# A change to a kernel

A Trainium2 kernel in raw Bass. Each change is traced through the code before it is run; then its result is given, and at the end why.

## The inputs

From the reference program:

~~~python
D_MODEL = 1024
BATCH = 1
SEQ = 512
DEPTH = 2
N_MEM = 256
D_MIX = D_MODEL
D_RWKV = D_MIX // 2
RW_HEAD = 64
RW_HEADS = D_RWKV // RW_HEAD
RW_W_RANK = 64
RW_A_RANK = 64
RW_G_RANK = 128
RW_V_RANK = 32
RW_SPLITS = [D_RWKV, 2 * D_RWKV, 3 * D_RWKV, 3 * D_RWKV + RW_W_RANK, 3 * D_RWKV + RW_W_RANK + RW_A_RANK]
RW_COLS = 3 * D_RWKV + RW_W_RANK + RW_A_RANK + RW_G_RANK
D_S5 = D_MIX - D_RWKV
S5_CH = 16
S5_GROUPS = D_S5 // S5_CH
S5_STATE = 64
D_IN = RW_COLS + D_S5
XA_HEADS = 4
XA_HEAD = D_MODEL // XA_HEADS
PEER_HEADS = 8
PEER_NKEYS = 128
PEER_N = PEER_NKEYS * PEER_NKEYS
PEER_DQ = 256
PEER_DHALF = PEER_DQ // 2
PEER_TOPK = 16
PEER_BLOCK = 128
RMS_EPS = 1e-6
GN_EPS = 64e-5
kernel_name = 'hybrid_rwkv7_s5_peer_memxattn'
~~~

The reference program's inputs, by name, type and shape:

~~~text
x: float32 [1, 512, 1024]
mem: float32 [1, 256, 1024]
norm_mix: float32 [2, 1024]
w_in: float32 [2, 1024, 2304]
rw_mu: float32 [2, 1792]
rw_w0: float32 [2, 512]
rw_w2: float32 [2, 64, 512]
rw_a0: float32 [2, 512]
rw_a2: float32 [2, 64, 512]
rw_g2: float32 [2, 128, 512]
rw_kk: float32 [2, 512]
rw_ka: float32 [2, 512]
rw_rk: float32 [2, 8, 64]
rw_v0: float32 [1, 512]
rw_v1: float32 [1, 1024, 32]
rw_v2: float32 [1, 32, 512]
rw_lnx_g: float32 [2, 512]
rw_lnx_b: float32 [2, 512]
s5_a_re: float32 [2, 32, 64]
s5_a_im: float32 [2, 32, 64]
s5_log_dt: float32 [2, 32]
s5_b_re: float32 [2, 32, 64, 16]
s5_b_im: float32 [2, 32, 64, 16]
s5_c_re: float32 [2, 32, 16, 64]
s5_c_im: float32 [2, 32, 16, 64]
s5_d: float32 [2, 512]
s5_glu_w: float32 [2, 512, 512]
s5_glu_b: float32 [2, 512]
s5_out_g: float32 [2, 512]
w_out: float32 [2, 1024, 1024]
norm_xa: float32 [2, 1024]
norm_mem: float32 [2, 1024]
xa_wq: float32 [2, 1024, 1024]
xa_wk: float32 [2, 1024, 1024]
xa_wv: float32 [2, 1024, 1024]
xa_wo: float32 [2, 1024, 1024]
norm_ffn: float32 [2, 1024]
peer_wq: float32 [2, 1024, 2048]
peer_keys: float32 [2, 8, 2, 128, 128]
peer_u: float32 [2, 16384, 1024]
peer_v: float32 [2, 16384, 1024]
norm_final: float32 [1024]
~~~

## The kernel

This version passes the check below. Parts that the changes do not touch are left out, as marked.

~~~python
import math
from contextlib import ExitStack
import concourse.bass as bass
from concourse import mybir
F32 = mybir.dt.float32
BF16 = mybir.dt.bfloat16
F32R = mybir.dt.float32r
ALU = mybir.AluOpType
ACT = mybir.ActivationFunctionType
AX = mybir.AxisListType
P = 128
D = 1024
KD = D // P
T = 512
DEPTH = 2
N_MEM = 256
D_HALF = 512
KH = D_HALF // P
RW_TILES = 14
IN_TILES = 18
HEADS, HEAD = 8, 64
CH = 64
NCH = T // CH
TB = T // P
S5_PAIRS = 16
S5_C = 16
SC = 8
SN = T // SC
XA_HEADS, XA_HEAD = 4, 256
PH, NKEY, TOPK = 8, 128, 16
HALF_KEYS = NKEY // 2
RMS_EPS, GN_EPS = 1e-6, 64e-5
# ... lines 33 to 47 left out
        self.sem, self.base, self.n = sem, 0, 0
    def at(self, n):
        return self.base + n
# ... lines 51 to 54 left out
        self.nc, self.ctx, self.dram, self.known = nc, ctx, dram, {}
        self.c, self.made = {}, 0
        self.xT = self.vec = self.vectors = None
# ... lines 58 to 73 left out
    def link(ins):
        s.n += 1
        ins.then_inc(s.sem, 1)
        engine.wait_ge(s.sem, s.n)
# ... lines 78 to 91 left out
        link(pool.affine_select(out=wide[:, k, :], in_=hm, compare_op=ALU.is_gt if strict else ALU.is_ge,
                                fill=0.0, base=0, pattern=[[1, P]], channel_multiplier=-1))
        both(c["gram_mask"][:, k, :], wide[:, k, :])
    link(pool.affine_select(out=wide[:, 0, :], in_=hm, compare_op=ALU.is_gt, fill=0.0, base=0,
                            pattern=[[-1, P]], channel_multiplier=1))
# ... lines 97 to 104 left out
        link(pool.affine_select(out=o[:, :, 1, :], in_=o[:, :, 1, :], compare_op=ALU.is_ge, fill=0.0,
                                base=0, pattern=[[-2 * b, P // (2 * b)], [0, b]], channel_multiplier=1))
        link(pool.affine_select(out=o[:, :, 1, :], in_=o[:, :, 1, :], compare_op=ALU.is_gt, fill=0.0,
                                base=b, pattern=[[2 * b, P // (2 * b)], [0, b]], channel_multiplier=-1))
# ... lines 109 to 113 left out
    link(pool.affine_select(out=ev, in_=ev, compare_op=ALU.not_equal, fill=1.0, base=-1,
                            pattern=[[-2, P // 2], [0, 1]], channel_multiplier=1))
# ... lines 116 to 118 left out
    squared, summed, meaned, rooted = (pg.counts(f"norm_{n}") for n in ("squared", "summed", "meaned", "rooted"))
# ... lines 120 to 124 left out
        root, rstd = (ctx.enter_context(pg.sbuf(n, [P, T], F32)) for n in ("final_root", "final_rstd"))
        ps = [ctx.enter_context(pg.psum(f"final_ps{b}", [P, T // 2], F32)) for b in range(2)]
        halves = [slice(h * T // 2, (h + 1) * T // 2) for h in range(2)]
# ... lines 128 to 179 left out
    at = VEC[name] + k
# ... lines 181 to 192 left out
        self.high, self.low = (pg.placed(f"{name}_x_{n}", [P, KD, T], F32R, at) for n, at in (("high", high), ("low", low)))
# ... lines 194 to 198 left out
def vec(pg, name):
    n = {"mu": RW_TILES}.get(name, KD if name.startswith("norm") else KH)
    return pg.vec[:, VEC[name]:VEC[name] + n]
def mixer(pg, layer):
    nc, dram = pg.nc, pg.dram
    def buf(own, name, shape):
        return own.enter_context(pg.sbuf(name, shape, F32))
    with ExitStack() as whole:
        mixT = buf(whole, "mixT", [P, KD, T])
        with ExitStack() as rw:
# ... lines 209 to 212 left out
            with ExitStack() as inner:
# ... lines 214 to 219 left out
                e_in = [m[n][:, :, :].rearrange("p t n -> p (t n)").rearrange("p (g a n) -> p g a n", g=4, a=2)
                        for n in ("kk", "lw", "cum", "v")]
                taps = m["ar"][:, :, :, :, :].rearrange("p t b a n -> p (t b a n)").rearrange("p (t k n) -> p t k n", t=4, n=P)
                u_by_step = m["rk"][:, 1].rearrange("p t n -> p (t n)").rearrange("p (t g n) -> p t g n", t=KH, g=4)
# ... lines 224 to 226 left out
                s_sum = buf(inner, "s5_sum", [P, 4, 4, 2, SN])
            rounded = {n: rw.enter_context(pg.sbuf(f"{n}_rounded", sh, F32R)) for n, sh in shared.items()}
            buf(rw, "states_kept", [P, 2, NCH, KH, HEAD])
            rounded["sum"] = rw.enter_context(pg.sbuf("sum_rounded", [P, KH, T], F32R))
            st["both"] = states
# ... lines 232 to 238 stand in the diff
    lw, cum, e, av, kk = (m[n] for n in ("lw", "cum", "e", "av", "kk"))
    rT, kT, gate, uT = rk[:, 0], rk[:, 1], mixT[:, 0:KH, :], mixT[:, KH:KD, :]
    p_end = m["p_end"]
    squared, summed, meaned, rooted = (pg.counts(f"norm_{n}") for n in ("squared", "summed", "meaned", "rooted"))
# ... lines 243 to 248 left out
    small_loaded, squashed, cleared = pg.counts("lora_loaded"), pg.counts("lora_squashed"), pg.counts("cleared")
    low, low_taken = pg.counts("lora_summed"), pg.counts("lora_taken")
    v1_summed, v1_taken, v2_summed, v2_taken = (pg.counts(n) for n in ("v1_summed", "v1_taken", "v2_summed", "v2_taken"))
    first_loaded, first_stored = pg.counts("v_first_loaded"), pg.counts("v_first_stored")
    kk_made, kk_squared, kk_summed, kk_rooted = (pg.counts(n) for n in ("kk_made", "heads_squared", "heads_summed", "heads_rooted"))
    kk_turned, kk_widened, kk_spread, kk_scaled = pg.counts("turned"), pg.counts("heads_widened"), pg.counts("spread"), pg.counts("kk_scaled")
# ... lines 255 to 257 left out
             [wag[:, i, :] for i in range(2)]
# ... lines 259 to 265 stand in the diff
        buf("in_x_room", [P, KD, T])
        raw = [buf(f"in_w{b}", [P, D]) for b in range(IN_RAW)]
        wh, wl = ([buf(f"in_w_{n}{b}", [P, D], F32R) for b in range(IN_SPLIT)] for n in ("high", "low"))
        raw_of = lambda j: first["raw"][j] if j < 2 else raw[j % IN_RAW]
# ... lines 270 to 285 stand in the diff
            def load(j):
# ... lines 287 to 291 left out
            sp.dma_start(wa[0:64], dram["w2"][layer]).then_inc(small_loaded.sem, 16)
            sp.dma_start(wa[64:128], dram["a2"][layer]).then_inc(small_loaded.sem, 16)
# ... lines 294 to 300 stand in the diff
                    sp.dma_start(dram["xa_k"][1][:, k0:k1, :], pg.k_out[:, k0:k1, :]).then_inc(k_stored.sem, 16)
                for l in range(DEPTH):
                    own = slice(l * S5_PAIRS, (l + 1) * S5_PAIRS)
# ... lines 304 to 310 left out
            if layer == 0:
# ... lines 312 to 314 left out
                sp.wait_ge(k_stored.sem, k_stored.at(16 * len(K_PARTS)))
# ... lines 316 to 321 stand in the diff
        @block.tensor
        def _(pe):
            def tile(j):
# ... lines 325 to 327 left out
                for n, k in enumerate(PLANE_ORDER):
# ... lines 329 to 333 left out
                    w = slice(k * P, (k + 1) * P)
# ... lines 335 to 352 stand in the diff
                    pe.wait_ge(small_loaded.sem, small_loaded.at(16 * small))
                if j in LORA_AFTER:
# ... lines 355 to 377 stand in the diff
                    pe.wait_ge(v1_taken.sem, v1_taken.at(1))
                    for t in (0, 1) if j == 11 else (2, 3):
                        if t >= 2:
                            pe.wait_ge(v2_taken.sem, v2_taken.at(t - 1))
                        pe.matmul(ps[(4, 7)[t % 2]][:, :], v2[:, t * P:(t + 1) * P], vl[:, :], start=True, stop=True) \
# ... lines 383 to 390 left out
        def _(act):
            def high(j):
# ... lines 393 to 395 left out
                    act.wait_ge(loaded[j % IN_RAW].sem, loaded[j % IN_RAW].at(16 * ((j - 2) // IN_RAW + 1)))
# ... lines 397 to 417 stand in the diff
                act.wait_ge(squares_added.sem, squares_added.at(n - 2))
# ... lines 419 to 421 left out
            act.activation(root, rstd, ACT.Sqrt).then_inc(rooted.sem, 1)
            for j in range(IN_TILES):
                if j + IN_SPLIT < IN_TILES:
                    high(j + IN_SPLIT)
                if j == 2:
                    act.wait_ge(shifted.sem, shifted.at(2))
                    act.activation(wag[:, 1, :], wag[:, 1, :], ACT.Sigmoid)
                    act.activation(wag[0:64, 0, :], wag[0:64, 0, :], ACT.Tanh).then_inc(squashed.sem, 1)
                if j in LORA_AFTER:
                    take_lora(j - 3, LORA_AFTER[j])
                if j in (5, 6):
                    for t in (2 * (j - 5), 2 * (j - 5) + 1):
                        act.wait_ge(kk_made.sem, kk_made.at(t + 1))
                        act.activation(kk_sq[:, t, :], kk[:, t, :], ACT.Square).then_inc(kk_squared.sem, 1)
                if j == 7:
                    act.wait_ge(logs_made.sem, logs_made.at(1))
                    act.activation(lw[:, :, :], lw[:, :, :], ACT.Exp, scale=DECAY_SCALE).then_inc(exps_made.sem, 1)
# ... lines 439 to 449 stand in the diff
                    act.wait_ge(b_made.sem, b_made.at(1))
                    for t in (0, 1) if j == 12 else (2, 3):
                        act.wait_ge(v2_summed.sem, v2_summed.at(t + 1))
                        act.activation(av[:, t, :], ps[(4, 7)[t % 2]][:, :], ACT.Sigmoid, bias=vec(pg, "v0")[:, t:t + 1]) \
                            .then_inc(v2_taken.sem, 1)
        @block.vector
        def _(dve):
# ... lines 457 to 508 left out
            dve.tensor_scalar(rstd, ps[7][:, :], 1.0 / D, RMS_EPS, ALU.mult, ALU.add).then_inc(meaned.sem, 1)
            if layer:
                dve.wait_ge(small_loaded.sem, small_loaded.at(16 * small))
                dve.tensor_tensor(v1[:, :, :], v1[:, :, :], gain.rearrange("p (k a) -> p k a", a=1).to_broadcast([P, KD, 32]), ALU.mult) \
                    .then_inc(v1_scaled.sem, 1)
            dve.wait_ge(rooted.sem, rooted.at(1))
            link(dve.reciprocal(rstd, root))
            dve.wait_ge(cleared.sem, cleared.at(1))
            for j in range(IN_TILES):
# ... lines 518 to 522 left out
                if 2 <= j < 6:
                    t = j - 2
# ... lines 525 to 531 stand in the diff
                        last = dve.tensor_tensor_scan(cum[:, t, :], pg.c["chunk_keep"][:, :], lw[:, t, :], 0.0, ALU.mult, ALU.add)
# ... lines 533 to 539 stand in the diff
                    dve.wait_ge(low_taken.sem, low_taken.at(12))
                    for t in range(KH):
                        last = dve.tensor_scalar(ka[:, t, :], av[:, t, :], -1.0, vec(pg, "ka")[:, t:t + 1], ALU.add, ALU.mult)
                    link(last)
# ... lines 544 to 551 stand in the diff
                    receive((2, 3))
                if j == 10:
                    for t in range(KH):
                        dve.wait_ge(kk_spread.sem, kk_spread.at(t + 1))
                        last = dve.tensor_tensor(kk[:, t, :], kk[:, t, :], wide[t][:, :], ALU.mult)
# ... lines 557 to 586 left out
                if j == 16:
                    dve.wait_ge(rk_summed.sem, rk_summed.at(1))
                    for t in range(KH):
                        last = dve.tensor_tensor(e[:, t, :], wide[t][:, :], v[:, t, :], ALU.mult)
                    link(last)
# ... lines 592 to 598 stand in the diff
    for s, n in ((v1_summed, 1), (v1_taken, 1), (v2_summed, KH), (v2_taken, KH), (first_loaded, 16)) if layer else \
# ... lines 600 to 618 left out
def rwkv_chunks(pg, layer, r, st, ps, e_in, first_taps, uT, u_by_step):
# ... lines 620 to 624 left out
    taps_loaded = pg.counts("s5_taps_loaded")
    with ExitStack() as ctx:
        def buf(name, shape):
            return [ctx.enter_context(pg.sbuf(f"{name}{s}", shape, F32)) for s in range(SEATS)]
        tok = buf("tok", [P, 2, 5, P])
        gram = buf("gram", [P, 4, 4, CH])
        low, inner = (buf(n, [P, 4, CH]) for n in ("low", "inner"))
# ... lines 632 to 634 left out
        halves = [(h, slice(64 * h, 64 * h + 64)) for h in range(2)]
# ... lines 636 to 803 left out
                        dve.tensor_tensor(st["rq"][:, p, tb * P:(tb + 1) * P].rearrange("p (c n) -> p c n", c=2), ends[:, :, q, 1, :],
                                          r["ar"][:, p, tb, 1, :].rearrange("p (c n) -> p c n", c=2), ALU.add)
# ... lines 806 to 852 left out
HALF_TILES = [("glu", i) for i in range(4)] + [("first", i) for i in range(7)] + [("second", i) for i in range(7)] + \
# ... lines 854 to 856 left out
MAP_PIECES = [(part, k0) for part in (1, 0) for k0 in (0, SC // 2)]
def mixer_tail(pg, layer, m, st, banks, e_in, u_by_step, s_sum, taps, rounded, mixT):
    nc, dram = pg.nc, pg.dram
    y, rq, hh, bonus = st["y"], st["rq"], st["hh"], m["e"]
# ... lines 861 to 867 left out
    squared, var_summed, varied, rooted = (pg.counts(n) for n in ("heads_squared", "heads_summed", "gn_varied", "heads_rooted"))
    turned, widened, spread, spread_taken = (pg.counts(n) for n in ("turned", "heads_widened", "spread", "gn_spread_taken"))
    in_loaded = [pg.counts(f"s5_in_loaded{t}") for t in range(4)]
    s_in, s_taken = pg.counts("s5_in_summed"), pg.counts("s5_in_taken")
    turns_loaded, taps_loaded = pg.counts("s5_loaded"), pg.counts("s5_taps_loaded")
    map_loaded, map_made = [pg.counts(f"s5_map_loaded{b}") for b in range(2)], pg.counts("s5_map_made")
    x_made, y_in, skipped, cleared = (pg.counts(n) for n in ("s5_states_made", "s5_y_summed", "s5_skipped", "cleared"))
# ... lines 875 to 884 left out
    with ExitStack() as ctx:
        def buf(name, shape, dt=F32):
# ... lines 887 to 898 stand in the diff
        both = rounded["ar"][:, :, :, :, :].rearrange("p t b a n -> p (t b a n)").rearrange("p (a t n) -> p a t n", a=2, n=T)
# ... lines 900 to 913 stand in the diff
        @block.sync
        def _(sp):
            def load(j):
                kind, i = HALF_TILES[j]
# ... lines 918 to 922 left out
            sp.wait_ge(taps_loaded.sem, taps_loaded.at(16))
            sp.dma_start(taps[:, 2:4], dram["s5_taps"][layer][:, 2:4]).then_inc(taps_loaded.sem, 16)
            sp.dma_start(taps[:, 0], dram["s5_taps"][layer][:, 0]).then_inc(taps_loaded.sem, 16)
            sp.dma_start(turns[:, :, :, :], dram["s5_turns"][layer]).then_inc(turns_loaded.sem, 16)
            for n in range(len(MAP_PIECES)):
                part, k0 = MAP_PIECES[n]
                if n >= 2:
                    sp.wait_ge(map_made.sem, map_made.at(n - 1))
                sp.dma_start(packed[n % 2][:, :, :, :], dram["s5_g"][layer][:, part, k0:k0 + SC // 2]).then_inc(map_loaded[n % 2].sem, 16)
# ... lines 932 to 934 left out
            for j in range(NHALF, len(HALF_TILES)):
                load(j)
                if j == 13:
                    sp.wait_ge(out_summed.sem, out_summed.at(1))
# ... lines 939 to 944 stand in the diff
            def taps_of(some):
                for j in some:
                    t, k = j // SC, j % SC
                    pe.matmul(yps[t][:, k:SC, :], taps[:, t, k, :], u8[:, t, 0:SC - k, :],
                              start=(k == 0), stop=False, skip_group_check=True)
            def half_tile(j, k0=0, k1=KH):
                kind, i = HALF_TILES[j]
# ... lines 952 to 965 left out
            halves = [(h, slice(64 * h, 64 * h + 64)) for h in range(2)]
            def s5_in(some):
                for j in some:
                    t, g, part = j // 8, j // 2 % 4, j % 2
                    if g == part == 0:
# ... lines 971 to 978 stand in the diff
                if n >= 2:
                    pe.wait_ge(stepped.sem, stepped.at(n - 1))
                for p in range(KH):
                    for h, hs in halves:
                        last = pe.matmul(step_ps[hs, p, :], st["f"][hs, n, p, :], hh[hs, n - 1, p, :], start=True, stop=True)
# ... lines 984 to 987 left out
            pe.wait_ge(taps_loaded.sem, taps_loaded.at(48))
            taps_of(range(2 * SC, 3 * SC))
            for t in range(KH):
                pe.wait_ge(s_taken.sem, s_taken.at(t + 1))
                for n in range(1, NCH):
                    for h, hs in halves:
                        last = pe.matmul(at_front[t][hs, n * CH:(n + 1) * CH], hh[hs, n - 1, t, :],
                                         rq[hs, t, n * CH:(n + 1) * CH], start=True, stop=True)
                last.then_inc(y_summed.sem, 1)
            taps_of(range(3 * SC, 3 * SC + 4))
            for t in range(KH):
                pe.wait_ge(y_added.sem, y_added.at(t + 1))
# ... lines 1000 to 1013 stand in the diff
                        q, rows = 4 * t + g, slice(32 * g, 32 * g + 32)
                        last = pe.matmul(yps[t][rows, k, :], out_map[part][:, k, q, :], x[:, part, q, 0:SN],
# ... lines 1016 to 1029 stand in the diff
            s5_out(3, 0)
            pe.wait_ge(x_made.sem, x_made.at(2))
            for t in range(KH):
                s5_out(t, 1).then_inc(y_in.sem, 1)
# ... lines 1034 to 1040 left out
            for j in range(4, 8):
                pe.wait_ge(skipped.sem, skipped.at(j - 3))
# ... lines 1043 to 1052 left out
        def _(act):
# ... lines 1054 to 1067 left out
            def widen(n):
                part, k0 = MAP_PIECES[n]
                act.wait_ge(map_loaded[n % 2].sem, map_loaded[n % 2].at(16 * (n // 2 + 1)))
                for h in range(2):
# ... lines 1072 to 1077 stand in the diff
            for g in range(4):
                act.activation(s_sum[:, :, g].rearrange("p t a n -> p t (a n)"), in_ps[g][:, :].rearrange("p (t n) -> p t n", n=P),
                               ACT.Copy).then_inc(s_taken.sem, 1)
# ... lines 1081 to 1085 left out
            for t in range(KH):
# ... lines 1087 to 1097 stand in the diff
                act.wait_ge(glu_high.sem, glu_high.at(2 * t + 1))
                split_high(act, rhs["glu"][0][:, t, :], yT[:, t, :]).then_inc(glu_high.sem, 1)
            for i in range(KH):
# ... lines 1101 to 1104 left out
                act.activation(glu[:, i, :], place["glu"][i][:, :], ACT.Sigmoid, bias=vec(pg, "glu_b")[:, i:i + 1]).then_inc(gated.sem, 1)
# ... lines 1106 to 1112 left out
            act.activation(rstd[:, :], rstd[:, :], ACT.Sqrt).then_inc(out_rooted.sem, 1)
# ... lines 1114 to 1124 left out
        def _(dve):
            link = linker(dve, vec_step)
            def low(j):
# ... lines 1128 to 1133 left out
            def turn(j):
                q = slice(8 * (j % 2), 8 * (j % 2) + 8)
                pairs = s_sum[:, :, :, :, :].rearrange("p t g a n -> p (t g) a n")[:, q]
                out, part, by = ((tmp[:, 0], 0, rotr), (tmp[:, 1], 1, roti), (sc[:, 0], 0, roti), (sc[:, 1], 1, rotr))[j // 2]
# ... lines 1138 to 1141 left out
            dve.wait_ge(turns_loaded.sem, turns_loaded.at(16))
# ... lines 1143 to 1145 left out
            for t in range(KH):
                dve.wait_ge(y_summed.sem, y_summed.at(t + 1))
                dve.tensor_tensor(y[:, t, CH:T], y[:, t, CH:T], at_front[t][:, CH:T], ALU.add).then_inc(y_added.sem, 1)
# ... lines 1149 to 1159 left out
            scan = lambda part: dve.tensor_tensor_scan(pairs(sc[:, part]), pairs(keep), pairs(rot[:, part]), 0.0, ALU.mult, ALU.add)
            scan(0)
# ... lines 1162 to 1171 stand in the diff
            dve.tensor_tensor(x[:, 1, :, 1:SN + 1], rot[:, 0], rot[:, 1], ALU.add).then_inc(x_made.sem, 1)
            for t in range(KH):
                dve.wait_ge(spread.sem, spread.at(t + 1))
                last = dve.scalar_tensor_tensor(out=y[:, t, :], in0=y[:, t, :], scalar=vec(pg, "lnx_g")[:, t:t + 1],
# ... lines 1176 to 1179 left out
            for t in range(KH):
                dve.wait_ge(y_in.sem, y_in.at(t + 1))
                dve.scalar_tensor_tensor(out=yT[:, t, :], in0=uT[:, t, :], scalar=vec(pg, "s5_d")[:, t:t + 1], in1=ps[4 + t][:, :],
                                         op0=ALU.mult, op1=ALU.add).then_inc(skipped.sem, 1)
# ... lines 1184 to 1221 left out
            def take(j):
                i = HALF_TILES[j][1]
                dve.wait_ge(summed.sem, summed.at(j + 1))
                dve.tensor_tensor(pg.xT[:, i, :], pg.xT[:, i, :], place["second"][i][:, :], ALU.add).then_inc(taken.sem, 1)
# ... lines 1226 to 1244 left out
            take(seconds[7])
# ... lines 1246 to 1252 stand in the diff
        s.passed(n)
    for j in range(len(HALF_TILES)):
        loaded[j % NHALF].passed(16)
SMALL = 24
RING = 4
KGROUPS = {"b": ((0, 4), (4, 8)), "c": ((0, 3), (3, 6), (6, 9))}
PROLOGUE_TILES = [(x, l, i) for x, l in (("k", 0), ("v", 0), ("v", 1), ("k", 1)) for i in range(KD)]
# ... lines 1260 to 1263 left out
def prologue(pg):
    nc, c, dram = pg.nc, pg.c, pg.dram
    LQ = DEPTH * S5_PAIRS
    basics_made, made, cleared, taps_cleared = (pg.counts(n) for n in ("basics_made", "constants_made", "cleared", "taps_cleared"))
    pool_step, vec_step = pg.counts("pool_step"), pg.counts("vec_step")
    vec_loaded, small_loaded, raw_loaded = pg.counts("vectors_loaded"), pg.counts("s5_small_loaded"), pg.counts("s5_loaded")
# ... lines 1270 to 1272 left out
    squared, summed, meaned, rooted = (pg.counts(f"norm_{n}") for n in ("squared", "summed", "meaned", "rooted"))
# ... lines 1274 to 1287 left out
    with ExitStack() as ctx:
        def buf(name, shape):
            return ctx.enter_context(pg.sbuf(name, shape, F32))
# ... lines 1291 to 1295 left out
        root, rstd = buf("mem_root", [P, N_MEM]), buf("mem_rstd", [P, N_MEM])
# ... lines 1297 to 1299 left out
        small = buf("s5_small", [P, SMALL, LQ])
# ... lines 1301 to 1306 left out
        both = buf("s5_both", [P, 2, 4, S5_PAIRS, 16])
# ... lines 1308 to 1325 left out
            sp.dma_start(pg.vectors[:, :, :], dram["vec"].rearrange("l p n -> p l n")).then_inc(vec_loaded.sem, 16)
# ... lines 1327 to 1362 left out
                    sp.dma_start(pg.xT[:, k:k + 2, :], dram["xT"][:, k:k + 2, :]).then_inc(x_loaded.sem, 16)
# ... lines 1364 to 1727 left out
            split_low(dve, ahead_tile["low"][:, :], ahead_tile["raw"][0][:, :], ahead_tile["high"][:, :]).then_inc(low_made.sem, 1)
# ... lines 1729 to 1746 left out
XA_RING, XA_OWN = 3, 4
XA_UNITS = [(hd, tb) for hd in range(XA_HEADS) for tb in range(TB)]
def cross_attention(pg, layer):
    nc, dram = pg.nc, pg.dram
# ... lines 1751 to 1758 left out
    squared, squares_summed, meaned, rooted = (pg.counts(f"norm_{n}") for n in ("squared", "summed", "meaned", "rooted"))
# ... lines 1760 to 1764 left out
        def buf(name, shape, offset, dt=F32):
            return pg.placed(name, shape, dt, offset)
        v, kT, qT = buf("xa_v", [P, 2, D], 41376), buf("xa_k", [P, KD, N_MEM], 49568), buf("xa_q", [P, KD, T], 57760)
        ahead, after = pg.to_xa, pg.to_peer
# ... lines 1769 to 1772 left out
        probT, rstd, root = buf("xa_probT", [P, 2, 2, T], 90528), buf("xa_rstd", [P, T], 188960), buf("xa_root", [P, T], 191008)
        prob, stats = buf("xa_prob", [P, 2, N_MEM], 193056), buf("xa_stats", [P, 3, units], 195104)
        ps = [ctx.enter_context(pg.psum(f"xa_ps{b}", [P, T], F32)) for b in range(8)]
# ... lines 1776 to 2023 left out
RAWQ = 4
# ... lines 2025 to 2042 left out
DOWN = list(range(NKEY - KEPT, NKEY)) + list(range(NKEY - KEPT))
# ... lines 2044 to 2058 left out
STREAM = stream_order()
UPS = len(STREAM)
# ... lines 2061 to 2077 left out
    onehots_made, spread, gates_taken = pg.counts("onehots_made"), pg.counts("spread"), pg.counts("gates_taken")
# ... lines 2079 to 2083 left out
    squared, meaned, rooted, squares_summed = (pg.counts(f"norm_{n}") for n in ("squared", "meaned", "rooted", "summed"))
# ... lines 2085 to 2087 left out
    after, follows = pg.to_front, layer + 1 < DEPTH
# ... lines 2089 to 2096 left out
        def buf(name, shape, dt=F32, own=ctx):
            return own.enter_context(pg.sbuf(name, shape, dt))
# ... lines 2099 to 2109 left out
        row = [buf(f"row{b}", [P, D]) for b in range(NROW)]
# ... lines 2111 to 2141 left out
        ps = [ctx.enter_context(pg.psum(f"peer_ps{b}", [P, T], F32)) for b in range(KD)]
# ... lines 2143 to 2315 left out
                pe.matmul(ps[k][:, TD:T], own_sum[:, k * P:(k + 1) * P], pg.c["ident"][:, :], start=True, stop=True).then_inc(own_turned.sem, 1)
# ... lines 2317 to 2662 left out
                split_low(dve, ahead_tile["low"][:, :], ahead_tile["raw"][0][:, :], ahead_tile["high"][:, :]).then_inc(low_made.sem, 1)
# ... lines 2664 to 2697 left out
def build(nc, dram, out):
    with ExitStack() as ctx:
        def keep(name, shape, dt=F32):
            return ctx.enter_context(nc.sbuf_tensor(name, shape, dt))
        pg = Program(nc, ctx, dram)
        pg.xT = keep("xT", [P, KD, T])
        pg.vectors = keep("vec", [P, DEPTH, NVEC])
# ... lines 2705 to 2708 left out
        pg.to_front = Ahead(pg, "front", 212960, 143904, (115232, 117280), 113184)
        for high, low, raw1, of in ((45472, 61856, 57760, 0), (45472, 49568, 53664, 1)):
            pg.front_tile.append({"raw": [pg.placed(f"front_tile{of}_w{b}", [P, D], F32, at) for b, at in ((0, 41376), (1, raw1))],
                                  "high": pg.placed(f"front_tile{of}_high", [P, D], F32R, high),
                                  "low": pg.placed(f"front_tile{of}_low", [P, D], F32R, low)})
        pg.rot, pg.keep = pg.placed("s5_rot", [P, 2, DEPTH * S5_PAIRS, SN], F32, 70176), pg.placed("s5_keep", [P, DEPTH * S5_PAIRS, SN], F32, 86560)
        pg.k_out = pg.placed("mem_sq", [P, KD, N_MEM], F32, 49568)
        prologue(pg)
        pg.to_xa = Ahead(pg, "xa", 207648, 143904, (224032,), 226080)
        pg.to_peer = Ahead(pg, "peer", 212960, 196576, (147680,), 145632)
        pg.xa_tile = [pg.placed(f"xa_first_{n}", [P, D], dt, at)
                      for n, dt, at in (("w", F32, 176672), ("high", F32R, 168480), ("low", F32R, 172576))]
        pg.peer_tiles = [pg.placed(f"peer_tile{b}", [P, D], F32, 74144 + b * 4096) for b in range(NRAW)]
        pg.peer_split = [pg.placed(f"peer_tile_{n}", [P, D], F32R, at) for n, at in (("high", 86432), ("low", 98720))]
        for layer in range(DEPTH):
# ... lines 2724 to 2776 left out
    dram, sent = {}, {}
# ... lines 2778 to 2780 left out
        dram[name] = nc.dram_tensor(f"in_{name}", v.shape, mybir.dt.from_np(v.dtype), kind="ExternalInput").ap()
# ... lines 2782 to 2786 left out
        dram[name] = nc.dram_tensor(name, shape, F32, kind="Internal").ap()
# ... lines 2788 to 2791 left out
~~~

## The check

Each version is built for the chip and then run in the instruction-level simulator with its race detector on. The run must end, and the outputs must be finite and agree with the reference within bounds. A version can fail by a data race, a semaphore race, a deadlock, NaN or inf, wrong values, a read of memory that it has not written, or a refusal by the build. The simulator fills memory that was never written with NaN and refuses most reads of bytes that still belong to an earlier tile.

## Change 1, to the kernel above

~~~diff
--- before.py
+++ after.py
@@ -232,7 +232,14 @@
             mixer_tail(pg, layer, m, st, banks, e_in, u_by_step, s_sum, taps, rounded, mixT)
 IN_ORDER = (12, 13, 4, 5, 6, 7, 0, 1, 2, 3, 8, 9, 10, 11, 14, 15, 16, 17)
 IN_RAW, IN_SPLIT, IN_ZB = 3, 3, 3
-LORA_AFTER = {3: "w", 4: "a", 5: "g"}
+LORA_AFTER = {3: (("w", 0), ("a", 0), ("w", 1), ("a", 1)), 4: (("w", 2), ("a", 2), ("w", 3), ("a", 3)),
+              5: tuple(("g", t) for t in range(4))}
+def head_rows(act, pg, out):
+    for tb in range(TB):
+        rows = slice(32 * tb, 32 * tb + 32)
+        own = pg.c["ident"][rows, 32 * tb:32 * tb + 2 * KH].rearrange("p (h a) -> p h a", a=1)
+        last = act.activation(out[rows, :].rearrange("p (h n) -> p h n", n=HEAD), own.to_broadcast([32, 2 * KH, HEAD]), ACT.Copy)
+    return last
 def front(pg, layer, m):
     nc, dram = pg.nc, pg.dram
     mixT, v, rk, wag, ar = m["mixT"], m["v"], m["rk"], m["wag"], m["ar"]
@@ -259,7 +266,7 @@
     gain, mu = vec(pg, "norm_mix"), vec(pg, "mu")
     ahead, first, ready = pg.to_front, pg.front_tile[layer], READY[layer]
     place = lambda j: (2, 3, 0, 1)[j] if j < 4 else j % 2
-    small = 3 + 2 * (layer > 0)
+    small = 3 + 5 * (layer > 0)
     with ExitStack() as ctx:
         def buf(name, shape, dt=F32):
             return ctx.enter_context(pg.sbuf(name, shape, dt))
@@ -270,16 +277,17 @@
         high_of = lambda j: wh[j % IN_SPLIT] if j else first["high"]
         low_of = lambda j: wl[j % IN_SPLIT] if j else first["low"]
         zb = [buf(f"zb{b}", [P, T + 1]) for b in range(IN_ZB)]
-        turned = buf("kk_root", [P, TB, 2 * KH])
+        turned, pick = buf("kk_root", [P, P]), buf("kk_pick", [P, 62])
         root, rstd = v[:, 0, :], buf("in_rstd", [P, T])[:, :]
         scratch = ar[:, :, :, :, :].rearrange("p t b a n -> p (t b a n)").rearrange("p (x t n) -> p x t n", x=2, n=T)
         kk_sq, ka = scratch[:, 0], scratch[:, 1]
         wa, g2 = scratch[:, 1, 0, :], scratch[:, 1, 1, :]
         if layer:
-            v1, v2, vl = buf("v1", [P, KD, 32]), buf("v2", [32, T]), buf("vl", [32, T])
+            v1, v2, vl = buf("v1", [P, KD, 32]), buf("v2", [P, T]), buf("vl", [P, T])
         ps = [ctx.enter_context(pg.psum(f"front_ps{b}", [P, T], F32)) for b in range(8)]
         wide = [ps[b] for b in (2, 3, 5, 6)]
-        sums = ps[4][:, 0:TB * 2 * KH].rearrange("p (b h) -> p b h", b=TB)
+        lora_ps = wide
+        sums = ps[4][:, 0:P]
         block = ctx.enter_context(nc.Block())
         @block.sync
         def _(sp):
@@ -294,7 +302,8 @@
             sp.dma_start(g2, dram["g2"][layer]).then_inc(small_loaded.sem, 16)
             if layer:
                 sp.dma_start(v1[:, :, :], dram["v1"][layer - 1]).then_inc(small_loaded.sem, 16)
-                sp.dma_start(v2[:, :], dram["v2"][layer - 1]).then_inc(small_loaded.sem, 16)
+                for c in range(4):
+                    sp.dma_start(v2[32 * c:32 * c + 32, :], dram["v2"][layer - 1]).then_inc(small_loaded.sem, 16)
             load(4)
             if layer == 0:
                 for k0, k1 in K_PARTS:
@@ -316,6 +325,7 @@
                 sp.wait_ge(turns_stored.sem, turns_stored.at(32 * DEPTH))
         @block.gpsimd
         def _(pool):
+            pool.memset(pick[:, :], 0.0)
             for b in range(IN_ZB):
                 last = pool.memset(zb[b][:, 0:1], 0.0)
             last.then_inc(cleared.sem, 1)
@@ -335,18 +345,18 @@
                     last = product(pe, ps[place(j)][:, :], (high_of(j)[:, w], low_of(j)[:, w]), (ahead.high[:, k, :], ahead.low[:, k, :]),
                                    n == 0, n == KD - 1)
                 last.then_inc(in_summed.sem, 1)
-            def lora(n, kind):
+            def lora(n, some):
                 pe.wait_ge(squashed.sem, squashed.at(1))
                 if n == 0:
                     pe.wait_ge(in_taken.sem, in_taken.at(2))
-                for t in range(KH):
-                    x = 4 * n + t
-                    if x >= 2:
-                        pe.wait_ge(low_taken.sem, low_taken.at(x - 1))
+                for i, (kind, t) in enumerate(some):
+                    x = 4 * n + i
+                    if x >= 4:
+                        pe.wait_ge(low_taken.sem, low_taken.at(x - 3))
                     cols = slice(t * P, (t + 1) * P)
                     lhs, rhs = {"w": (wa[0:64, cols], wag[0:64, 0, :]), "a": (wa[64:128, cols], wag[64:128, 0, :]),
                                 "g": (g2[:, cols], wag[:, 1, :])}[kind]
-                    pe.matmul(ps[2 + x % 2][:, :], lhs, rhs, start=True, stop=True).then_inc(low.sem, 1)
+                    pe.matmul(lora_ps[x % 4][:, :], lhs, rhs, start=True, stop=True).then_inc(low.sem, 1)
             for j in range(IN_TILES):
                 tile(j)
                 if j == 2:
@@ -355,23 +365,26 @@
                     if j == 5 and layer:
                         pe.wait_ge(v1_scaled.sem, v1_scaled.at(1))
                         for k in range(KD):
-                            last = pe.matmul(ps[7][0:32, :], v1[:, k, :], pg.xT[:, k, :], start=(k == 0), stop=(k == KD - 1))
+                            last = pe.matmul(ps[7][32 * (k % 4):32 * (k % 4) + 32, :], v1[:, k, :], pg.xT[:, k, :],
+                                             start=(k < 4), stop=(k >= 4))
                         last.then_inc(v1_summed.sem, 1)
                         pe.wait_ge(v1_summed.sem, v1_summed.at(1))
                     lora(j - 3, LORA_AFTER[j])
                 if j == 7:
                     pe.wait_ge(kk_squared.sem, kk_squared.at(KH))
-                    heads = pg.c["head_ones"][:, :].rearrange("p (h n) -> p h n", n=HEAD)[:, :, 0]
-                    for tb in range(TB):
-                        for t in range(KH):
-                            last = pe.matmul(sums[:, tb, 2 * t:2 * t + 2], kk_sq[:, t, tb * P:(tb + 1) * P], heads, start=True, stop=True)
+                    pe.wait_ge(cleared.sem, cleared.at(2))
+                    for t in range(KH):
+                        for tb in range(TB):
+                            last = pe.matmul(sums[32 * tb:32 * tb + 32, :], pick[:, 30 - 2 * t:62 - 2 * t], kk_sq[:, t, tb * P:(tb + 1) * P],
+                                             start=(t == 0), stop=(t == KH - 1))
                     last.then_inc(kk_summed.sem, 1)
                 if j == 9:
+                    pe.wait_ge(kk_turned.sem, kk_turned.at(1))
                     pe.wait_ge(kk_widened.sem, kk_widened.at(1))
                     pe.wait_ge(low_taken.sem, low_taken.at(12))
                     for t in range(KH):
                         for tb in range(TB):
-                            last = pe.matmul(wide[t][:, tb * P:(tb + 1) * P], kk_sq[:, tb, t * P:(t + 1) * P], pg.c["ident"][:, :],
+                            last = pe.matmul(wide[t][:, tb * P:(tb + 1) * P], kk_sq[32 * tb:32 * tb + 32, 0, t * P:(t + 1) * P], turned[32 * tb:32 * tb + 32, :],
                                              start=True, stop=True)
                         last.then_inc(kk_spread.sem, 1)
                 if j in (11, 14) and layer:
@@ -397,21 +410,24 @@
                 if j >= IN_SPLIT:
                     act.wait_ge(in_summed.sem, in_summed.at(j - IN_SPLIT + 1))
                 split_high(act, high_of(j)[:, :], raw_of(j)[:, :]).then_inc(high_made.sem, 1)
-            def take_lora(n, kind):
-                for t in range(KH):
-                    x = 4 * n + t
+            def take_lora(n, some):
+                for i, (kind, t) in enumerate(some):
+                    x = 4 * n + i
                     act.wait_ge(low.sem, low.at(x + 1))
                     if kind == "g":
                         if layer and t == 0:
                             act.wait_ge(v1_summed.sem, v1_summed.at(1))
-                        act.activation(gate[:, t, :], ps[2 + x % 2][:, :], ACT.Copy).then_inc(low_taken.sem, 1)
+                        act.activation(gate[:, t, :], lora_ps[x % 4][:, :], ACT.Copy).then_inc(low_taken.sem, 1)
                     else:
                         out, bias = {"w": (lw, "w0"), "a": (av, "a0")}[kind]
                         if layer == 0 and kind == "a" and t == 0:
                             act.wait_ge(turns_stored.sem, turns_stored.at(32 * DEPTH))
-                        act.activation(out[:, t, :], ps[2 + x % 2][:, :], ACT.Sigmoid, bias=vec(pg, bias)[:, t:t + 1]) \
+                        act.activation(out[:, t, :], lora_ps[x % 4][:, :], ACT.Sigmoid, bias=vec(pg, bias)[:, t:t + 1]) \
                             .then_inc(low_taken.sem, 1)
             high(1)
+            act.wait_ge(cleared.sem, cleared.at(1))
+            act.activation(pick[:, 30:32], pg.c["head_ones"][:, :].rearrange("p (h n) -> p h n", n=HEAD)[:, :, 0], ACT.Copy) \
+                .then_inc(cleared.sem, 1)
             for n in range(ready["highs"], KD):
                 scaled_high(act, pg, ahead, "norm_mix", PLANE_ORDER[n], layer).then_inc(x_high_made.sem, 1)
             for n in range(ready["squares"], KD):
@@ -439,11 +455,8 @@
                     act.activation(e[:, :, :], cum[:, :, :], ACT.Exp, scale=DECAY_SCALE).then_inc(exps_made.sem, 1)
                 if j == 8:
                     act.wait_ge(kk_summed.sem, kk_summed.at(1))
-                    act.activation(turned[:, :, :], sums, ACT.Sqrt).then_inc(kk_rooted.sem, 1)
-                    act.wait_ge(kk_turned.sem, kk_turned.at(1))
-                    act.activation(kk_sq.rearrange("p b (h n) -> p b h n", n=HEAD),
-                                   turned[:, :, :].rearrange("p b (h a) -> p b h a", a=1).to_broadcast([P, TB, 2 * KH, HEAD]), ACT.Copy) \
-                        .then_inc(kk_widened.sem, 1)
+                    act.activation(turned[:, :], sums, ACT.Sqrt).then_inc(kk_rooted.sem, 1)
+                    head_rows(act, pg, kk_sq[:, 0, :]).then_inc(kk_widened.sem, 1)
                     act.wait_ge(exps_made.sem, exps_made.at(2))
                     act.activation(cum[:, :, :], cum[:, :, :], ACT.Exp, scale=-DECAY_SCALE).then_inc(exps_made.sem, 1)
                 if j in (12, 15) and layer:
@@ -525,7 +538,7 @@
                     dve.wait_ge(shifted.sem, shifted.at(j + 1))
                     dve.tensor_scalar(kk[:, t, :], kT[:, t, :], vec(pg, "kk")[:, t:t + 1], None, ALU.mult).then_inc(kk_made.sem, 1)
                 if j == 5:
-                    dve.wait_ge(low_taken.sem, low_taken.at(4))
+                    dve.wait_ge(low_taken.sem, low_taken.at(8))
                     if layer == 0:
                         dve.wait_ge(turns_stored.sem, turns_stored.at(32 * DEPTH))
                     for t in range(KH):
@@ -533,7 +546,7 @@
                     link(last)
                 if j == 6 and layer:
                     dve.wait_ge(v1_summed.sem, v1_summed.at(1))
-                    dve.tensor_tensor(vl[:, :], ps[7][0:32, :], rstd[0:32], ALU.mult).then_inc(v1_taken.sem, 1)
+                    dve.tensor_tensor(vl[:, :], ps[7][:, :], rstd, ALU.mult).then_inc(v1_taken.sem, 1)
                 if j == 6:
                     dve.tensor_tensor(lw[:, :, :], cum[:, :, :], lw[:, :, :], ALU.subtract).then_inc(logs_made.sem, 1)
                 if j == 7:
@@ -544,8 +557,8 @@
                     link(dve.scalar_tensor_tensor(out=kT, in0=ka, scalar=1.0, in1=kT, op0=ALU.add, op1=ALU.mult))
                 if j == 8:
                     dve.wait_ge(kk_rooted.sem, kk_rooted.at(1))
-                    link(dve.tensor_scalar(turned[:, :, :], turned[:, :, :], 1e-12, None, ALU.max))
-                    dve.reciprocal(turned[:, :, :], turned[:, :, :]).then_inc(kk_turned.sem, 1)
+                    link(dve.tensor_scalar(turned[:, :], turned[:, :], 1e-12, None, ALU.max))
+                    dve.reciprocal(turned[:, :], turned[:, :]).then_inc(kk_turned.sem, 1)
                 if j == 9:
                     dve.wait_ge(exps_made.sem, exps_made.at(2))
                     link(dve.tensor_copy(p_end[:, :, :], chunks(e[:, :, :])[:, :, :, CH - 1]))
@@ -592,7 +605,7 @@
     for s, n in ((squared, KD), (summed, 1), (meaned, 1), (rooted, 1), (v1_scaled, 1 if layer else 0), (x_high_made, KD), (x_low_made, KD),
                  (squares_added, KD - 1), (first_raw_loaded[0], 16), (first_raw_loaded[1], 16),
                  (high_made, IN_TILES), (low_made, IN_TILES), (in_summed, IN_TILES), (in_taken, IN_TILES), (shifted, RW_TILES),
-                 (small_loaded, 16 * small), (squashed, 1), (cleared, 1), (low, 12), (low_taken, 12), (kk_made, KH), (kk_squared, KH),
+                 (small_loaded, 16 * small), (squashed, 1), (cleared, 2), (low, 12), (low_taken, 12), (kk_made, KH), (kk_squared, KH),
                  (kk_summed, 1), (kk_rooted, 1), (kk_turned, 1), (kk_widened, 1), (kk_spread, KH), (kk_scaled, 1), (logs_made, 1), (exps_made, 3),
                  (rk_made, 1), (rk_summed, 1), (heads_scaled, 1), (b_made, 1)):
         s.passed(n)
@@ -887,12 +900,13 @@
             return ctx.enter_context(pg.sbuf(name, shape, dt))
         turns, x = buf("s5_turns", [P, 3, S5_PAIRS, SN]), buf("s5_x", [P, 2, S5_PAIRS, SN + 1])
         wl = [buf(f"half_low{b}", [P, HT], F32R) for b in range(NHALF)]
-        first_high, root, rstd = buf("first_high", [P, KH, T], F32R), buf("gn_root", [P, TB, 2 * KH]), buf("glu_rstd", [P, T])
+        first_high, rstd = buf("first_high", [P, KH, T], F32R), buf("glu_rstd", [P, T])
         rot, sc, tmp = (flat(m[n][:, :, :]).rearrange("p (a q n) -> p a q n", a=2, n=SN) for n in ("kk", "lw", "cum"))
         out_map = [st["both"][:, :, :, :, :].rearrange("p a c t n -> p (a c t n)").rearrange("p (k q c) -> p k q c", k=SC, c=32),
                    buf("s5_map", [P, SC, S5_PAIRS, 32])]
         packed = [buf("s5_map_packed", [P, SC // 2, S5_PAIRS, 16]),
                   m["wag"][:, :, :].rearrange("p a n -> p (a n)").rearrange("p (k q c) -> p k q c", k=SC // 2, c=16)]
+        root, pick = buf("gn_root", [P, P]), buf("gn_pick", [P, 62])
         raw = [flat(m["v"][:, :, :])[:, b * HT:(b + 1) * HT] for b in range(NHALF)]
         wh = [flat(rounded["rk"][:, 1])[:, b * HT:(b + 1) * HT] for b in range(NHALF)]
         glu_rhs = [rounded[n][:, :, :] for n in ("kk", "lw")]
@@ -900,14 +914,13 @@
         rhs = {"glu": glu_rhs, "second": [both[:, 0], both[:, 1]],
                "first": [first_high[:, :, :], rounded["sum"][:, :, :]]}
         glu = turns[:, :, :, :].rearrange("p a q n -> p (a q n)")[:, 0:KH * T].rearrange("p (t n) -> p t n", n=T)
-        wide = rq.rearrange("p t n -> p (t n)").rearrange("p (b n) -> p b n", n=T)
         rotr, roti, keep = (turns[:, j] for j in range(3))
         ps = [banks[b // 2][:, b % 2, :] for b in TAIL_BANKS]
         at_front = [ps[b] for b in (1, 2, 3, 0)]
         step_ps = ps[4][:, 0:KH * HEAD].rearrange("p (t n) -> p t n", n=HEAD)
         in_ps = at_front
         yps = [ps[4 + t][:, :].rearrange("p (s n) -> p s n", s=SC) for t in range(KH)]
-        sums = ps[0][:, 0:TB * 2 * KH].rearrange("p (b h) -> p b h", b=TB)
+        sums = ps[0][:, 0:P]
         place = {"glu": at_front, "first": [ps[b] for b in (4, 5, 6, 7, 1, 2, 3, 0)]}
         place["second"] = place["first"]
         block = ctx.enter_context(nc.Block())
@@ -939,6 +952,7 @@
                     sp.dma_start(pg.xa_tile[0][:, :], dram["xa_wq"][layer, 0]).then_inc(ahead_loaded.sem, 16)
         @block.gpsimd
         def _(pool):
+            pool.memset(pick[:, :], 0.0)
             pool.memset(x[:, :, :, 0:1], 0.0).then_inc(cleared.sem, 1)
         @block.tensor
         def _(pe):
@@ -971,8 +985,9 @@
                         pe.wait_ge(in_loaded[t].sem, in_loaded[t].at(IN_LOADS[t]))
                     bank = in_ps[g][:, t * P:(t + 1) * P].rearrange("p (a n) -> p a n", a=2)
                     for b in range(2):
-                        last = pe.matmul(bank[:, part, :], e_in[t][:, g, part, b * P:(b + 1) * P], u_by_step[:, t, g, b * SN:(b + 1) * SN],
-                                         start=(b == 0), stop=(b == 1))
+                        for h, hs in halves:
+                            last = pe.matmul(bank[hs, part, :], e_in[t][:, g, part, b * P + 64 * h:b * P + 64 * h + 64],
+                                             u_by_step[:, t, g, b * SN:(b + 1) * SN], start=(b == 0), stop=(b == 1))
                 return last
             groups, each = 4 * 4 * 2, -(-4 * 4 * 2 // (NCH - 2))
             for n in range(1, NCH - 1):
@@ -1000,14 +1015,13 @@
                 pe.matmul(at_front[t][:, :], pg.c["head_ones"][:, :], y[:, t, :], start=True, stop=True).then_inc(mean_summed.sem, 1)
             taps_of(range(3 * SC + 4, 4 * SC))
             pe.wait_ge(squared.sem, squared.at(KH))
-            heads = pg.c["head_ones"][:, :].rearrange("p (h n) -> p h n", n=HEAD)[:, :, 0]
-            for tb in range(TB):
-                for t in range(KH):
-                    last = pe.matmul(sums[:, tb, 2 * t:2 * t + 2], rq[:, t, tb * P:(tb + 1) * P], heads, start=True, stop=True)
-                if tb < TB - 1:
-                    taps_of(range(tb, tb + 1))
+            pe.wait_ge(cleared.sem, cleared.at(2))
+            for t in range(KH):
+                for tb in range(TB):
+                    last = pe.matmul(sums[32 * tb:32 * tb + 32, :], pick[:, 30 - 2 * t:62 - 2 * t], rq[:, t, tb * P:(tb + 1) * P],
+                                     start=(t == 0), stop=(t == KH - 1))
             last.then_inc(var_summed.sem, 1)
-            taps_of(range(TB - 1, SC))
+            taps_of(range(0, SC))
             def s5_out(t, part):
                 for k in range(SC):
                     for g in range(4):
@@ -1016,14 +1030,14 @@
                                          start=False, stop=part == 1, skip_group_check=True)
                 return last
             pe.wait_ge(map_made.sem, map_made.at(len(MAP_PIECES)))
-            pe.wait_ge(cleared.sem, cleared.at(1))
             pe.wait_ge(x_made.sem, x_made.at(1))
             s5_out(0, 0)
             s5_out(1, 0)
+            pe.wait_ge(turned.sem, turned.at(1))
             pe.wait_ge(widened.sem, widened.at(1))
             for t in range(KH):
                 for tb in range(TB):
-                    last = pe.matmul(at_front[t][:, tb * P:(tb + 1) * P], wide[:, tb, t * P:(t + 1) * P], pg.c["ident"][:, :],
+                    last = pe.matmul(at_front[t][:, tb * P:(tb + 1) * P], rq[32 * tb:32 * tb + 32, 0, t * P:(t + 1) * P], root[32 * tb:32 * tb + 32, :],
                                      start=True, stop=True)
                 last.then_inc(spread.sem, 1)
             s5_out(2, 0)
@@ -1072,6 +1086,9 @@
                     last = act.activation(out_map[part][:, k0:k0 + SC // 2, :, 16 * h:16 * h + 16], packed[n % 2][:, :, :, :], ACT.Copy,
                                           scale=pg.c["head_ones"][:, HEAD * h:HEAD * h + 1])
                 last.then_inc(map_made.sem, 1)
+            act.wait_ge(cleared.sem, cleared.at(1))
+            act.activation(pick[:, 30:32], pg.c["head_ones"][:, :].rearrange("p (h n) -> p h n", n=HEAD)[:, :, 0], ACT.Copy) \
+                .then_inc(cleared.sem, 1)
             widen(0)
             widen(1)
             act.wait_ge(s_in.sem, s_in.at(1))
@@ -1087,11 +1104,8 @@
                 act.wait_ge(centred.sem, centred.at(t + 1))
                 act.activation(rq[:, t, :], y[:, t, :], ACT.Square).then_inc(squared.sem, 1)
             act.wait_ge(varied.sem, varied.at(1))
-            act.activation(root[:, :, :], root[:, :, :], ACT.Sqrt).then_inc(rooted.sem, 1)
-            act.wait_ge(turned.sem, turned.at(1))
-            act.activation(wide.rearrange("p b (h n) -> p b h n", n=HEAD),
-                           root[:, :, :].rearrange("p b (h a) -> p b h a", a=1).to_broadcast([P, TB, 2 * KH, HEAD]), ACT.Copy) \
-                .then_inc(widened.sem, 1)
+            act.activation(root[:, :], root[:, :], ACT.Sqrt).then_inc(rooted.sem, 1)
+            head_rows(act, pg, rq[:, 0, :]).then_inc(widened.sem, 1)
             for t in range(KH):
                 act.wait_ge(skipped.sem, skipped.at(t + 1))
                 act.activation(yT[:, t, :], yT[:, t, :], ACT.Gelu_apprx_tanh).then_inc(glu_high.sem, 1)
@@ -1162,10 +1176,10 @@
             link(scan(1))
             dve.tensor_tensor(tmp[:, 0], sc[:, 0], rotr, ALU.mult)
             dve.wait_ge(var_summed.sem, var_summed.at(1))
-            dve.tensor_scalar(root[:, :, :], sums, 1.0 / HEAD, GN_EPS, ALU.mult, ALU.add).then_inc(varied.sem, 1)
+            dve.tensor_scalar(root[:, :], sums, 1.0 / HEAD, GN_EPS, ALU.mult, ALU.add).then_inc(varied.sem, 1)
             link(dve.tensor_tensor(tmp[:, 1], sc[:, 1], roti, ALU.mult))
             dve.wait_ge(rooted.sem, rooted.at(1))
-            dve.reciprocal(root[:, :, :], root[:, :, :]).then_inc(turned.sem, 1)
+            dve.reciprocal(root[:, :], root[:, :]).then_inc(turned.sem, 1)
             dve.tensor_tensor(x[:, 0, :, 1:SN + 1], tmp[:, 0], tmp[:, 1], ALU.subtract).then_inc(x_made.sem, 1)
             dve.tensor_tensor(rot[:, 0], sc[:, 0], roti, ALU.mult)
             link(dve.tensor_tensor(rot[:, 1], sc[:, 1], rotr, ALU.mult))
@@ -1246,7 +1260,7 @@
             dve.wait_ge(taken.sem, taken.at(KD))
     for s, n in ((moved, NCH - 2), (stepped, NCH - 2), (y_summed, KH), (y_added, KH), (mean_summed, KH), (centred, KH), (squared, KH),
                  (var_summed, 1), (varied, 1), (rooted, 1), (turned, 1), (widened, 1), (spread, KH), (spread_taken, KH),
-                 (turns_loaded, 16), (taps_loaded, 48), (map_loaded[0], 32), (map_loaded[1], 32), (map_made, len(MAP_PIECES)), (x_made, 2), (y_in, KH), (skipped, KH), (cleared, 1),
+                 (turns_loaded, 16), (taps_loaded, 48), (map_loaded[0], 32), (map_loaded[1], 32), (map_made, len(MAP_PIECES)), (x_made, 2), (y_in, KH), (skipped, KH), (cleared, 2),
                  (high_made, len(HALF_TILES)), (low_made, len(HALF_TILES)), (summed, len(HALF_TILES)), (taken, KD),
                  (glu_high, 2 * KH), (glu_low, KH), (mix_made, KD), (mix_high, KD), (mix_low, KD), (gated, KH), (multiplied, KH), (gated_added, KH - 1),
                  (s_in, 1), (s_taken, 4), *((in_loaded[t], IN_LOADS[t]) for t in range(4)), (out_squared, KH), (out_summed, 1), (out_meaned, 1), (out_rooted, 1)):
~~~

### Trace

1. Hunks in order.
- `LORA_AFTER` interleaves w and a; new `head_rows` copies `ident` columns into 32-row blocks on ScalarE.
- `small` becomes 3 or 8.
- `turned` [P,P], new `pick` [P,62], `v2`/`vl` [P,T], `lora_ps` = banks 2,3,5,6, `sums` = `ps[4][:, 0:P]`.
- `v2` loaded four times.
- GpSimd clears `pick`.
- `lora` uses four banks and waits `low_taken` x-3.
- v1 matmuls go to quadrants of `ps[7]`; head sums go through `pick`; spread takes 32-row operands and waits `kk_turned`.
- `take_lora` follows; ScalarE fills `pick[:, 30:32]` and raises `cleared`.
- j==8 on ScalarE calls `head_rows` into `kk_sq[:, 0, :]`.
- VectorE: `low_taken` 8, full-height `vl`, flat `turned`.
- `cleared` total 2.
- Tail: `root` [P,P], `pick`, `wide` removed, `sums` = `ps[0][:, 0:P]`, memset.
- `s5_in` split into 64-column halves.
- Tail sums, waits on `cleared` and `turned`, spread, `pick` fill, `head_rows` into `rq[:, 0, :]`, flat `root`, `cleared` total 2.

2. `small`. Layer 1 issues `wa` twice, `g2`, `v1` and four `v2` loads: 8 DMAs, 128 = 16·8. Layer 0 has 3. The printed waits use the full `16 * small`, so no partial count is trusted.

3. `cleared`. GpSimd raises it to 1 on its last memset. ScalarE does `act.wait_ge(cleared.sem, cleared.at(1))` before its own increment to 2. Can ScalarE's increment meet VectorE's wait for 1? It exists only after GpSimd's. Totals are 2 in both phases. The `pick` memset carries no increment of its own; each Q7 core takes its instructions in order over its own partitions, and the last memset spans all 128 and completes only when all eight cores finish, so `pick` is covered. In the tail the removed `pe.wait_ge(cleared.sem, cleared.at(1))` guarded `x[:, :, :, 0:1]`; the earlier `cleared.at(2)` on TensorE implies it.

4. LoRA banks. x=0 (w0) bank 2, x=1 (a0) bank 3, x=2 (w1) bank 5, x=3 (a1) bank 6. x=4 waits `low_taken` 1, the read of x=0, and reuses bank 2. x=7 waits 4, bank 6. x=11 waits 8, the read of x=7, bank 6. Neighbouring w (rows 0:64) and a (rows 64:128) matmuls land in different banks. Within one bank, parity is kept for x<8 and each reuse sits behind a wait. Banks 2 and 3 keep `in_taken.at(2)`. Any earlier use of banks 5 and 6 in this block is in lines left out. The spread at j==9 reuses the four banks behind `low_taken.at(12)`.

5. `lw` scan. w3 is x=6, count 7; `low_taken.at(8)` covers it. Does the later count close a cycle? x=4..7 are issued after `tile(4)`, and ScalarE takes them at j=4 after `high(7)`, which waits `in_summed.at(5)`. None of the printed waits depends on VectorE's j==5 work. The `turns_stored` wait still precedes the first `av` write, now at x=1.

6. v1. k=0..3 write quadrants 0..3 of `ps[7]` with start; k=4..7 add onto quadrants 0..3. The Trainium skill, "PSUM — Partial Sum Buffer", states that a first matmul clears the written-bits of its bank only on the quadrants it writes, and that groups in different quadrants are independent. `vl` then holds four partial sums times `rstd`, and `v2` repeated in four blocks adds them over K=128. All 128 rows of `ps[7]`, `vl` and `v2` are written before use.

7. Head sums. t=0 takes `pick[:, 30:62]`, with the head columns at local 0,1; t=2 takes 26:58, local 4,5; t=3 takes 24:56, local 6,7. Row 32·tb+2t+h of `sums` is the sum of head 2t+h over the tokens of block tb. The four groups sit in four quadrants, started at t=0; these are column tiles with K=128 on disjoint partitions. Rows 8..31 of each quadrant are 0: Sqrt gives 0, `max` gives 1e-12, the reciprocal 1e12, finite. In the tail those rows become 1/sqrt(`GN_EPS`), finite too.

8. `head_rows`. Row 32·tb+h holds 1 in columns 64h..64h+63, and rows 8..31 of each block are zero, so the large values of step 7 multiply zero. Columns t·128..t·128+127 select heads 2t and 2t+1, which matches `wide[t]`. The overwrite of `kk_sq[:, 0, :]` follows `kk_summed.at(1)`, raised by the last of the head-sum matmuls, behind those reading it. In the tail `varied.at(1)` follows VectorE's `var_summed.at(1)`, so `rq[:, 0, :]` is free. The removed ScalarE waits on `kk_turned` and `turned` reappear on TensorE, the new reader.

9. Spread matmul in `front`: `pe.matmul(wide[t][:, tb * P:(tb + 1) * P], kk_sq[32 * tb:32 * tb + 32, 0, ...], turned[32 * tb:32 * tb + 32, :], start=True, stop=True)`.
- t=0, tb=0: operands at partition 0, output bank 2, columns 0:128, partitions 0:128.
- t=0, tb=1: operands at partition 32, bank 2, columns 128:256.
- tb=2 and tb=3: partitions 64 and 96, still bank 2.
- t=3, tb=3: partition 96, bank 6, straight after three other row tiles into bank 6.
The Trainium skill, "TensorE: Matmul & The Clock Gate", states that operands sliced at 32i:32i+32 land in distinct row groups and that such matmuls run concurrently, starting about 4 ns apart; program order of start and end does not keep them from overlapping. The Trainium skill, "PSUM — Partial Sum Buffer", states that different row tiles may not access one bank at once, that software must synchronise them, and that such writes into one bank and quadrant raise the collision error. Does a line separate them? The tb loop has no wait; `then_inc(kk_spread.sem, 1)` comes after the fourth matmul. Before the change these were K=128 matmuls in a single tile. Four row tiles now write all four quadrants of one bank unordered: a PSUM bank conflict, on layer 0, t=0.

10. Tail spread. `at_front[t][:, tb * P:(tb + 1) * P]` from `rq[32 * tb:32 * tb + 32, 0, ...]` and `root[32 * tb:32 * tb + 32, :]` has the same shape and no wait in the tb loop, so the conflict repeats on four banks. The reuse of `ps[0]`, which holds `sums`, is itself covered by `turned.at(1)`.

11. `s5_in`. Order is b0h0, b0h1, b1h0, b1h1. h0 writes partitions 0:64 and h1 64:128, both with K=128. The start of h1 clears quadrants 2 and 3 only, leaving h0's group open and intact. The values equal the unsplit form.

12. `taps_of(range(0, SC))` covers the same indices 0..7 as before, with k=0 starting `yps[0]` first. SBUF grows by about 630 bytes per partition in each phase; the total against the placed tensors cannot be formed from the printed lines.

13. Weighing. Counts, shapes, accumulation flags and values close in steps 2 to 8, 11 and 12. Step 9 does not close: four row tiles write one PSUM bank back to back without a wait, on every schedule, first at j==9 of `front` in layer 0, and again in the tail. The operands are at legal tile positions, so a refusal by the build is less likely. The run is expected to stop on that bank conflict as a data race.

Verdict before the run: it fails with a data race (chance of passing: 22 in 100).

### Result

The version failed with a data race.

~~~text
PsumBankConflict: PSUM bank conflict (core 0): PE WRITE(front_ps2_102) and the earlier PE WRITE(front_ps2_102) both use PSUM bank 2, partitions 0-31, and nothing orders them: the earlier instruction is PE instruction #662 and engine PE is only synchronized with PE instructions through #637. PSUM collision: two Tensor Engine matmuls from different row tiles (stationary operands at SBUF partitions 0 and 32, tiling mode 32x128) write the same PSUM bank quadrant (partitions 0-127 and 0-127) without ordering. The PE array runs different row tiles of one tiling mode concurrently; on trn2 this is NRT error 1004 (PSUM_COLLISION) at 4 or more fp32 columns per matmul and silently wrong sums at 1-2 columns.
Prior Instruction I-1980 :  PE Matmult wait:S[lora_taken]>=12 out=[dt.float32@front_ps2_102_set:[[512, 128], [1, 128]]] in=[dt.float32@kk_root_97_set:[[128, 32], [1, 128]], dt.float32@ar_81_set:[[4096, 32], [1, 128]]] start_tensor_calc=True stop_tensor_calc=True tile_size=(32, 128) tile_position=(0, 0) 
Current Instruction I-1981 :  PE Matmult out=[dt.float32@front_ps2_102_set+128:[[512, 128], [1, 128]]] in=[dt.float32@kk_root_97_set+4096:[[128, 32], [1, 128]], dt.float32@ar_81_set+131072:[[4096, 32], [1, 128]]] start_tensor_calc=True stop_tensor_calc=True tile_size=(32, 128) tile_position=(32, 0) 
~~~

## Trying a fix

Step 9 found this fault: instruction I-1981 writes `front_ps2_102` from row tile (32, 0) behind I-1980 from (0, 0), and PE is synchronized only through #637. Each bank needs a completion wait between row tiles. Looping `tb` outside needs three waits, and step 10's tail loop needs the same.

~~~diff
--- before.py
+++ after.py
@@ -383,9 +383,13 @@
                     pe.wait_ge(kk_widened.sem, kk_widened.at(1))
                     pe.wait_ge(low_taken.sem, low_taken.at(12))
-                    for t in range(KH):
-                        for tb in range(TB):
+                    for tb in range(TB):
+                        for t in range(KH):
                             last = pe.matmul(wide[t][:, tb * P:(tb + 1) * P], kk_sq[32 * tb:32 * tb + 32, 0, t * P:(t + 1) * P], turned[32 * tb:32 * tb + 32, :],
                                              start=True, stop=True)
-                        last.then_inc(kk_spread.sem, 1)
+                            if tb == TB - 1:
+                                last.then_inc(kk_spread.sem, 1)
+                        if tb < TB - 1:
+                            last.then_inc(kk_spread.sem, 1)
+                            pe.wait_ge(kk_spread.sem, kk_spread.at(tb + 1))
                 if j in (11, 14) and layer:
                     pe.wait_ge(v1_taken.sem, v1_taken.at(1))
@@ -566,5 +570,5 @@
                 if j == 10:
                     for t in range(KH):
-                        dve.wait_ge(kk_spread.sem, kk_spread.at(t + 1))
+                        dve.wait_ge(kk_spread.sem, kk_spread.at(t + TB))
                         last = dve.tensor_tensor(kk[:, t, :], kk[:, t, :], wide[t][:, :], ALU.mult)
                     link(last)
@@ -607,5 +611,5 @@
                  (high_made, IN_TILES), (low_made, IN_TILES), (in_summed, IN_TILES), (in_taken, IN_TILES), (shifted, RW_TILES),
                  (small_loaded, 16 * small), (squashed, 1), (cleared, 2), (low, 12), (low_taken, 12), (kk_made, KH), (kk_squared, KH),
-                 (kk_summed, 1), (kk_rooted, 1), (kk_turned, 1), (kk_widened, 1), (kk_spread, KH), (kk_scaled, 1), (logs_made, 1), (exps_made, 3),
+                 (kk_summed, 1), (kk_rooted, 1), (kk_turned, 1), (kk_widened, 1), (kk_spread, KH + TB - 1), (kk_scaled, 1), (logs_made, 1), (exps_made, 3),
                  (rk_made, 1), (rk_summed, 1), (heads_scaled, 1), (b_made, 1)):
         s.passed(n)
@@ -1036,9 +1040,13 @@
             pe.wait_ge(turned.sem, turned.at(1))
             pe.wait_ge(widened.sem, widened.at(1))
-            for t in range(KH):
-                for tb in range(TB):
+            for tb in range(TB):
+                for t in range(KH):
                     last = pe.matmul(at_front[t][:, tb * P:(tb + 1) * P], rq[32 * tb:32 * tb + 32, 0, t * P:(t + 1) * P], root[32 * tb:32 * tb + 32, :],
                                      start=True, stop=True)
-                last.then_inc(spread.sem, 1)
+                    if tb == TB - 1:
+                        last.then_inc(spread.sem, 1)
+                if tb < TB - 1:
+                    last.then_inc(spread.sem, 1)
+                    pe.wait_ge(spread.sem, spread.at(tb + 1))
             s5_out(2, 0)
             s5_out(3, 0)
@@ -1186,5 +1194,5 @@
             dve.tensor_tensor(x[:, 1, :, 1:SN + 1], rot[:, 0], rot[:, 1], ALU.add).then_inc(x_made.sem, 1)
             for t in range(KH):
-                dve.wait_ge(spread.sem, spread.at(t + 1))
+                dve.wait_ge(spread.sem, spread.at(t + TB))
                 last = dve.scalar_tensor_tensor(out=y[:, t, :], in0=y[:, t, :], scalar=vec(pg, "lnx_g")[:, t:t + 1],
                                                 in1=at_front[t][:, :], op0=ALU.mult, op1=ALU.mult)
@@ -1260,5 +1268,5 @@
             dve.wait_ge(taken.sem, taken.at(KD))
     for s, n in ((moved, NCH - 2), (stepped, NCH - 2), (y_summed, KH), (y_added, KH), (mean_summed, KH), (centred, KH), (squared, KH),
-                 (var_summed, 1), (varied, 1), (rooted, 1), (turned, 1), (widened, 1), (spread, KH), (spread_taken, KH),
+                 (var_summed, 1), (varied, 1), (rooted, 1), (turned, 1), (widened, 1), (spread, KH + TB - 1), (spread_taken, KH),
                  (turns_loaded, 16), (taps_loaded, 48), (map_loaded[0], 32), (map_loaded[1], 32), (map_made, len(MAP_PIECES)), (x_made, 2), (y_in, KH), (skipped, KH), (cleared, 2),
                  (high_made, len(HALF_TILES)), (low_made, len(HALF_TILES)), (summed, len(HALF_TILES)), (taken, KD),
~~~

Each round uses one row tile over four banks, and its last matmul must complete before the next row tile starts. Three round counts precede the four bank counts, so VectorE waits for `t + TB` and both totals become seven. A left-out wait on either spread counter would be counted wrongly. The tail has not been reached, so a clash of its larger buffers with placed tensors, or another hidden conflict, remains possible. A pass is likelier than not. Chance of passing: 77 in 100.

The patched version passed the check.

The run confirms that the patched version passes; it was not run on a chip. The patch cures the fault in both phases and gives up overlap between the row tiles of the spread. A layout that gave each bank a single row tile would need no such wait. The tail hunk was not tested alone; its need follows from the same rule, since its loop has the same shape.

## Why change 1 failed

Different row tiles of one tiling mode run concurrently and may not write one PSUM bank quadrant unordered. The rule comes from the message and agrees with the PSUM skill page cited in step 9. The kernel before the change wrote the spread into these banks with K=128 matmuls against `ident`, in a single row tile, where program order sufficed. With 128 columns per matmul, a chip would raise error 1004 too (not run).

The trace in hindsight. Step 9 decided it and named the pair that was reported. The tail conflict of step 10 was never reported; the patched version orders those lines too. Step 4 left the earlier use of banks 5 and 6 to left-out lines, and step 12 could not form the space total. The patched version keeps both, and its pass settles them for the simulator only.

To carry over. When a change slices matmul operands into row blocks of fewer than 128 partitions, list for each PSUM bank and quadrant which row tiles write it. Two row tiles of one tiling mode on one bank quadrant need a completion wait or an explicit drain between them, or separate banks.
